# A change to a kernel

A Trainium2 kernel in Tile. Each change is traced through the code before it is run; then its result is given, and at the end why.

## The inputs

From the reference program:

~~~python
D_MODEL = 1024
BATCH = 1
SEQ = 2048
DEPTH = 1
DEC_BATCH = 8
DEC_SEQ = 4
PAST_LEN = 4096
PAGE_SIZE = 128
D_MIX = D_MODEL
N_HEADS_ATT = 8
HEAD_DIM = 64
D_ATT = N_HEADS_ATT * HEAD_DIM
N_GROUPS_SGU = 8
SGU_GROUP_DIM = 64
D_SGU = N_GROUPS_SGU * SGU_GROUP_DIM
CHUNK = 128
BRANCHES = ((128, 1), (512, 4), (2048, 16))
WINDOW = max(w for w, _ in BRANCHES)
Q_BLOCK = 128
N_BUCKETS = 32
MAX_DISTANCE = WINDOW
D_FF = -(-8 * D_MODEL // (3 * 256)) * 256
D_IN = 3 * D_ATT + 2 * D_SGU
EPS = 1e-6
NEG_INF = -1e30
kernel_name = "hymba_dilated_sgu_decoder_step"
_drawn_inputs = setup_inputs
def setup_inputs(seed: int = 0) -> dict:
    key = jax.random.key(seed)
    ks = jax.random.split(key, 20)
    wb = min(WINDOW, PAST_LEN)
    f32 = jnp.float32
    nrm = lambda k, shape: jax.random.normal(k, shape, dtype=f32)
    return {
        "x_prompt": nrm(ks[0], (BATCH, SEQ, D_MODEL)),
        "x_sample": nrm(ks[1], (DEC_BATCH, DEC_SEQ, D_MODEL)),
        "cache_k_win": nrm(ks[2], (DEPTH, DEC_BATCH, wb, N_HEADS_ATT, HEAD_DIM)),
        "cache_v_win": nrm(ks[3], (DEPTH, DEC_BATCH, wb, N_HEADS_ATT, HEAD_DIM)),
        "norm1_g": 1.0 + 0.02 * nrm(ks[4], (DEPTH, D_MODEL)),
        "w_in": nrm(ks[5], (DEPTH, D_MODEL, D_IN)) * D_MODEL ** -0.5,
        "sgu_ln_g": 1.0 + 0.02 * nrm(ks[6], (DEPTH, D_SGU)),
        "sgu_ln_b": 0.02 * nrm(ks[7], (DEPTH, D_SGU)),
        "sgu_w": nrm(ks[8], (DEPTH, N_GROUPS_SGU, CHUNK, CHUNK)) * CHUNK ** -0.5,
        "sgu_b": 1.0 + 0.02 * nrm(ks[9], (DEPTH, N_GROUPS_SGU, CHUNK)),
        "w_out": nrm(ks[10], (DEPTH, D_MIX, D_MODEL)) * D_MIX ** -0.5,
        "norm2_g": 1.0 + 0.02 * nrm(ks[11], (DEPTH, D_MODEL)),
        "w_gate": nrm(ks[12], (DEPTH, D_MODEL, D_FF)) * D_MODEL ** -0.5,
        "w_up": nrm(ks[13], (DEPTH, D_MODEL, D_FF)) * D_MODEL ** -0.5,
        "w_down": nrm(ks[14], (DEPTH, D_FF, D_MODEL)) * D_FF ** -0.5,
        "rel_bias": 0.5 * nrm(ks[15], (N_BUCKETS, N_HEADS_ATT)),
        "final_g": 1.0 + 0.02 * nrm(ks[16], (D_MODEL,)),
    }
def setup_inputs(seed=0):
    import zlib
    import numpy as np
    out = dict(_drawn_inputs(seed))
    spreads = {}
    factors = {'norm1_g': 2.871,
     'sgu_ln_g': 2.743,
     'sgu_ln_b': 2.849,
     'sgu_b': 4.716,
     'norm2_g': 4.571,
     'final_g': 2.854}
    for name, (base, spread) in spreads.items():
        noise = np.random.default_rng([zlib.crc32(name.encode()), seed]).standard_normal(out[name].shape)
        drawn = base * np.exp(spread * noise) if base else spread * noise
        out[name] = jnp.asarray(drawn.astype(out[name].dtype))
    for name, factor in factors.items():
        out[name] = (out[name] * factor).astype(out[name].dtype)
    return out
~~~

## The kernel

This version passes the check below. Parts that the changes do not touch are left out, as marked.

~~~python
import math
from contextlib import ExitStack
import numpy as np
import concourse.bass as bass
import concourse.tile as tile
from concourse import mybir
from concourse._compat import with_exitstack
from concourse.masks import make_identity
F32 = mybir.dt.float32
F32R = mybir.dt.float32r
AF = mybir.ActivationFunctionType
OP = mybir.AluOpType
AX = mybir.AxisListType
PSUM = bass.MemoryType.PSUM
DRAM = bass.MemoryType.DRAM
P = 128
T = 2048
NT = T // P
D = 1024
KD = D // P
H = 8
C = 64
DA = 512
FF = 2816
NF = FF // P
SB = 8
ST = 4
SR = SB * ST
WB = 2048
EPS = 1e-6
BIG = 3.0e38
SL = 352
def dap(t, offset, pattern):
    return bass.AP(tensor=t.tensor, offset=t.offset + offset, ap=pattern)
@with_exitstack
def hymba_step(ctx: ExitStack, tc: tile.TileContext, A: dict, O: dict):
    nc = tc.nc
    sync, act, dve, pool, pe = nc.sync, nc.scalar, nc.vector, nc.gpsimd, nc.tensor
    consts = ctx.enter_context(tc.tile_pool(name="consts", bufs=1))
    psum = ctx.enter_context(tc.tile_pool(name="psum", bufs=2, space=PSUM))
    dram = ctx.enter_context(tc.tile_pool(name="dram", bufs=1, space=DRAM))
    def ps_s():
        return psum.tile([P, 2, 512], F32, name="ps_s", tag="s", bufs=2)
    def ps_t():
        return psum.tile([P, 512], F32, name="ps_t", tag="t", bufs=2)
    def ps_o():
        return psum.tile([P, 512], F32, name="ps_o", tag="o", bufs=2)
    qk_d = dram.tile([2, 2, DA, T], F32, name="qk_d")
    v_d = dram.tile([T, H, 2, C], F32, name="v_d")
    cat_d = dram.tile([D, T], F32, name="cat_d")
    o_d = dram.tile([4, DA, T], F32, name="o_d")
    st_d = dram.tile([H, 2, T], F32, name="st_d")
    f_d = dram.tile([H, 2, T], F32, name="f_d")
    l12_d = dram.tile([H, 768], F32, name="l12_d")
# ... lines 55 to 60 stand in the diff
    make_identity(nc, ident)
    g1c = consts.tile([P, KD], F32, name="g1c")
    sync.dma_start(g1c, A["norm1_c"])
    bias_s = consts.tile([P, 3, 1, ST * H], F32, name="bias_s")
    cats = consts.tile([P, KD, 2 * SR], F32R, name="cats")
    def rstd_of(ss, n, rows, width, pl):
        v = pl.tile([P, width], F32, name="rs_v", tag="rs_v", bufs=4)
        r = pl.tile([P, width], F32, name="rs_r", tag="rs_r", bufs=4)
        dve.tensor_scalar(v[:rows], ss, 1.0 / n, EPS, op0=OP.mult, op1=OP.add)
        act.activation(r[:rows], v[:rows], AF.Sqrt)
        dve.reciprocal(r[:rows], r[:rows])
        dve.scalar_tensor_tensor(v[:rows], v[:rows], r[:rows], r[:rows], op0=OP.mult, op1=OP.mult)
        dve.tensor_scalar(v[:rows], v[:rows], -0.5, 1.5, op0=OP.mult, op1=OP.add)
        dve.tensor_mul(r[:rows], r[:rows], v[:rows])
        return r
    def sumsq(junk, x, out):
        dve.scalar_tensor_tensor(junk, x, 1.0, x, op0=OP.mult, op1=OP.mult, accum_out=out)
    def split_sb(hi, lo, src, eng_hi=None):
        if eng_hi is None:
            act.activation(hi, src, AF.Copy)
        else:
            eng_hi.tensor_copy(hi, src)
        pool.tensor_sub(lo, src, hi.bitcast(F32))
    with ExitStack() as es:
        wp = es.enter_context(tc.tile_pool(name="wp", bufs=10))
        xp = es.enter_context(tc.tile_pool(name="xp", bufs=2))
        ep = es.enter_context(tc.tile_pool(name="ep", bufs=2))
# ... lines 88 to 116 left out
        def norm1(tt):
            xn = ep.tile([P, D], F32, name="xn", tag="hl", bufs=2)
# ... lines 119 to 143 left out
        def load_x(g):
            xh = xp.tile([P, KD, 512], F32R, name="xh", tag="xh")
            xl = xp.tile([P, KD, 512], F32R, name="xl", tag="xl")
# ... lines 147 to 153 left out
        def load_w(col, k):
            wh = wp.tile([P, 512], F32R, name="wh", tag="wh")
            wl = wp.tile([P, 512], F32R, name="wl", tag="wl")
            w_ = raw()
# ... lines 158 to 160 left out
        def put_T(which, zn, tt):
            pt = ps_t()
# ... lines 163 to 166 left out
            p3 = pt.rearrange("p (a b) -> p a b", a=4)
# ... lines 168 to 257 left out
        def tables():
# ... lines 259 to 263 left out
            pt = ps_s()
# ... lines 265 to 272 left out
            pt = ps_o()
# ... lines 274 to 278 left out
            pt = ps_o()
# ... lines 280 to 287 left out
        def first(w):
            ps = [ps_s(), ps_s()]
            for k in range(KD):
                wh, wl = w[k]
                xh, xl = xT[0]
# ... lines 293 to 298 left out
        for half in range(2):
            for kind in "qkvgu":
# ... lines 301 to 312 left out
                for g in (2 * half, 2 * half + 1):
# ... lines 314 to 318 left out
                    if begin and g == 0:
                        ps = first(w)
# ... lines 321 to 323 left out
                    xh, xl = xT[g]
                    for j2 in range(2):
                        ps = ps_s()
                        for a in range(2):
                            j = 2 * j2 + a
                            js = slice(j * P, (j + 1) * P)
                            for k in range(KD):
                                wh, wl = w[k]
# ... lines 332 to 338 left out
                if half == 0:
                    ps = ps_o()
# ... lines 341 to 347 left out
        for _ in sattn:
            pass
    with ExitStack() as es:
        hp_ = es.enter_context(tc.tile_pool(name="heads", bufs=1))
        ap_ = es.enter_context(tc.tile_pool(name="attn", bufs=2))
        def load_head(h):
            d = {}
            rows = slice(h * C, (h + 1) * C)
            for nm, w_, parts in (("qh", 0, (0, 0)), ("ql", 0, (1, 1)), ("k", 1, (0, 1))):
                t_ = hp_.tile([P, T], F32R, name=nm, tag="qk", bufs=6)
# ... lines 358 to 360 left out
            vb = hp_.tile([P, NT, 2 * C], F32R, name="vb", tag="v", bufs=3)
# ... lines 362 to 364 left out
            b12 = hp_.tile([P, 640], F32, name="b12", tag="b12", bufs=2)
# ... lines 366 to 370 left out
        def band_scores(it):
# ... lines 372 to 375 left out
            s = ps_s().rearrange("p a b -> p (a b)")
            n1 = 3 if nk == 5 else nk
            c0 = 512 - n1 * P
            segs = [(c0, 512, k0 * P)]
            if nk > n1:
                segs.append((512, 512 + (nk - n1) * P, (k0 + n1) * P))
            qs = slice(n * P, (n + 1) * P)
            for z, q in ((0, "qh"), (1, "ql")):
                for a, b_, t0 in segs:
                    pe.matmul(s[:, a:b_], d[q][:, qs], d["k"][:, t0:t0 + b_ - a], start=(z == 0), stop=(z == 1))
            e = ap_.tile([P, 640], F32, name="e", tag="e", bufs=4)
            dve.tensor_tensor_reduce(e[:, 0:w], s[:, c0:c0 + w], d["b12"][:, 640 - w:640], 1.0, BIG,
                                     OP.add, OP.min, st[:, 0, n:n + 1])
            it.update(e=e, k0=k0, nk=nk, w=w)
        def band_exp(it):
            e, st, n, w = it["e"], it["st"], it["n"], it["w"]
            act.activation(e[:, 0:w], e[:, 0:w], AF.Exp, bias=st[:, 0, n:n + 1], scale=-1.0,
                           accum_out=st[:, 1, n:n + 1])
        def band_turn(it):
# ... lines 395 to 413 stand in the diff
        def band_values(it, part):
            grp, d, G = it["grp"], it["d"], it["n"] // 4
            if part == 0:
                grp["o"] = ps_o()
# ... lines 418 to 429 stand in the diff
            ob = ap_.tile([P, 512], F32, name="ob", tag="ob", bufs=2)
            act.activation(ob, it["grp"]["o"], AF.Copy)
            sync.dma_start(dap(o_d, h * C * T + G * 512, [[DA * T, 2], [T, C], [1, 512]]), ob)
        def strided_scores(it):
            d, st, r4 = it["d"], it["st"], it["n"]
            s = ps_s()[:, 0, :]
            e = ap_.tile([P, 4, P], F32, name="e3", tag="e3", bufs=4)
            for a in range(4):
                qs = bass.ds(r4 * 4 + a, P, step=NT)
                pe.matmul(s[:, a * P:(a + 1) * P], d["qh"][:, qs], d["k"][:, qs], start=True, stop=False)
                pe.matmul(s[:, a * P:(a + 1) * P], d["ql"][:, qs], d["k"][:, qs], start=False, stop=True)
            for a in range(4):
                r = r4 * 4 + a
                dve.tensor_tensor_reduce(e[:, a, :], s[:, a * P:(a + 1) * P], d["b3"], 1.0, BIG,
                                         OP.add, OP.min, st[:, 2, r:r + 1])
            pool.tensor_sub(e, e, st[:, 2, r4 * 4:r4 * 4 + 4].unsqueeze(2).broadcast_to([P, 4, P]))
# ... lines 446 to 448 left out
        def strided_turn(it):
            pt = ps_t()
# ... lines 451 to 467 left out
        def strided_out(it):
            r4, grp, h = it["n"], it["grp"], it["h"]
            if r4 == 0:
                grp["o3"] = ap_.tile([P, P, NT], F32, name="o3", tag="o3", bufs=1)
# ... lines 472 to 478 left out
        def stats(h, st):
            pt = ps_t()
            pe.transpose(pt[0:32, 0:P], st[:, 0:2, :].rearrange("p a b -> p (a b)"), ident)
            sc = ap_.tile([32, P], F32, name="sc", tag="sc")
            dve.tensor_copy(sc, pt[0:32, 0:P])
            sync.dma_start(dap(st_d, h * 2 * T, [[P, 32], [1, P]]), sc)
            s12[h] = ap_.tile([P, 2, NT], F32, name="s12", tag="s12")
            sync.dma_start(s12[h], dap(st_d, h * 2 * T, [[NT, P], [T, 2], [1, NT]]))
        def weights_a(h, st):
            f = ap_.tile([P, 3, NT], F32, name="f", tag="f")
            dve.tensor_tensor(f[:, 2, :], s12[h][:, 0, :], st[:, 2, :], op=OP.min)
            dve.tensor_sub(f[:, 0, :], f[:, 2, :], s12[h][:, 0, :])
            dve.tensor_sub(f[:, 1, :], f[:, 2, :], st[:, 2, :])
            act.activation(f[:, 0:2, :], f[:, 0:2, :], AF.Exp)
            return f
        def weights_b(h, st, f):
            m = f[:, 2, :]
            dd = ap_.tile([P, 2, NT], F32, name="dd", tag="dd")
            dve.tensor_mul(dd[:, 0, :], f[:, 0, :], s12[h][:, 1, :])
            dve.tensor_mul(dd[:, 1, :], f[:, 1, :], st[:, 3, :])
            dve.tensor_add(m, dd[:, 0, :], dd[:, 1, :])
# ... lines 500 to 519 stand in the diff
            for r4 in range(4):
                items.append(dict(kind="s", h=h, n=r4, grp=grp))
            for n in range(NT):
# ... lines 523 to 529 stand in the diff
        heads, sts, fs = {}, {}, {}
        def begin(h):
            heads[h] = load_head(h)
            sts[h] = ap_.tile([P, 4, NT], F32, name="st", tag="st", bufs=3)
        def scores(it):
            it.update(d=heads[it["h"]], st=sts[it["h"]])
            (strided_scores if it["kind"] == "s" else band_scores)(it)
        free_v = 0
        for x, it in enumerate(items):
            h, n = it["h"], it["n"]
            if x == 0:
                at(-1, "misc", begin, 0)
                at(-1, "misc", begin, 1)
            elif it["kind"] == "b" and n == 6 and 1 <= h < H - 1:
                at(x, "misc", begin, h + 1)
            at(x, "scores", scores, it)
            if it["kind"] == "s":
                at(x + 2, "exp", strided_exp, it)
                at(x + 3, "turn", strided_turn, it)
                at(x + 4, "low", strided_low, it)
                at(x + 4, "values", strided_values, it)
                at(x + 5, "out", strided_out, it)
            else:
                at(x + 1, "exp", band_exp, it)
# ... lines 554 to 749 stand in the diff
    S = sp.tile([P, 3, SB, ST * H], F32, name="S_s")
    dve.memset(S, 0.0)
    def unit(src, zi, u, b, t, tag):
        xf = x = sp.tile([P, DA], F32, name=tag, tag="kv", bufs=3)
        base = b * WB * DA
        if u == 0:
            n = NFAR + ST
            sync.dma_start(xf[0:NFAR], dap(src, base + t * DA, [[16 * DA, NFAR], [1, DA]]))
            sync.dma_start(xf[NFAR:n], dap(src, base + 1920 * DA, [[DA, ST], [1, DA]]))
        elif u == 1:
            n = NMID
            sync.dma_start(xf[0:n], dap(src, base + (1536 + t) * DA, [[4 * DA, n], [1, DA]]))
        else:
            n = P
            sync.dma_start(xf[0:P - ST], dap(src, base + 1924 * DA, [[DA, P - ST], [1, DA]]))
            sync.dma_start(xf[P - ST:P], zs_d[zi, b * ST:(b + 1) * ST, :])
        return x, n
    for b in range(SB):
        kn, nn = unit(A["cache_k"], 1, 2, b, 0, "kn")
# ... lines 769 to 784 left out
    for bg in range(2):
        pt = ps_t()
# ... lines 787 to 791 left out
        pp = sp.tile([P, 3 * P], F32, name="pp", tag="pp", bufs=1)
# ... lines 793 to 795 left out
        pt = ps_t()
# ... lines 797 to 800 left out
        for bi in range(4):
            b = bg * 4 + bi
            for u in range(2):
                hi = bass.AP(tensor=z0.tensor, offset=z0.offset + u * ST * 2 * SR, ap=[list(z0.ap[0]), [2 * SR + H, ST], [1, H]])
                lo = bass.AP(tensor=z0.tensor, offset=z0.offset + u * ST * 2 * SR + SR, ap=[list(z0.ap[0]), [2 * SR + H, ST], [1, H]])
# ... lines 806 to 808 left out
            src = pT[:, 2, bi].rearrange("p t h -> p (t h)")
# ... lines 810 to 813 left out
            for u, t in [(2, 0)] + [(u, t) for u in range(2) for t in range(ST)]:
# ... lines 815 to 820 left out
                last = (u == 1 and t == ST - 1)
# ... lines 822 to 852 left out
    b12 = ((128, 1), (512, 4))
# ... lines 854 to 904 left out
    arrays, A, O = {}, {}, {}
    for name, a in _arrays(inputs).items():
        arrays[f"in_{name}_dram"] = a
        A[name] = nc.dram_tensor(f"in_{name}_dram", a.shape, mybir.dt.from_np(a.dtype), kind="ExternalInput").ap()
    for name, shape in _OUT.items():
        O[name] = nc.dram_tensor(f"out_{name}_dram", shape, F32, kind="ExternalOutput").ap()
# ... lines 911 to 917 left out
~~~

## The check

Each version is built for the chip and then run in the instruction-level simulator with its race detector on. The run must end, and the outputs must be finite and agree with the reference within bounds. A version can fail by a data race, a semaphore race, a deadlock, NaN or inf, wrong values, a read of memory that it has not written, or a refusal by the build. The simulator fills memory that was never written with NaN and refuses most reads of bytes that still belong to an earlier tile. Tile gives a tile its slot at its first write; tiles of one tag take their slots in the order in which the code first writes them, while other ready work may be reordered; a deadlock over slots is found when the kernel is built.

## Change 1, to the kernel above

~~~diff
--- before.py
+++ after.py
@@ -55,6 +55,8 @@
     l3_d = dram.tile([H, 256], F32, name="l3_d")
     b12_d = dram.tile([H, P, 640], F32, name="b12_d")
     b3_d = dram.tile([H, P, P], F32, name="b3_d")
+    x1_d = dram.tile([T, D], F32, name="x1_d")
+    x1s_d = dram.tile([SR, D], F32, name="x1s_d")
     cs_d = dram.tile([SR, D], F32, name="cs_d")
     zs_d = dram.tile([3, SR, DA], F32, name="zs_d")
     ident = consts.tile([P, P], F32, name="ident")
@@ -395,19 +397,21 @@
             n, e, k0, nk, grp = it["n"], it["e"], it["k0"], it["nk"], it["grp"]
             G, j = n // 4, n % 4
             if j == 0:
-                grp["ph"] = ap_.tile([P, 8, 4, P], F32R, name="ph", tag="ph", bufs=2)
-                grp["pl"] = ap_.tile([P, 8, 4, P], F32R, name="pl", tag="pl", bufs=2)
+                grp["ph"] = ap_.tile([P, 20, P], F32R, name="ph", tag="ph", bufs=2)
+                grp["pl"] = ap_.tile([P, 20, P], F32R, name="pl", tag="pl", bufs=2)
             i0 = k0 - (4 * G - 4)
             it["lo"] = []
             for a in range(0, nk, 3):
                 m = min(3, nk - a)
                 pt = ps_t()
                 for i in range(m):
-                    pe.transpose(pt[:, i * P:(i + 1) * P], e[:, (a + i) * P:(a + i + 1) * P], ident)
+                    c0 = (a + m - 1 - i) * P
+                    pe.transpose(pt[:, i * P:(i + 1) * P], e[:, c0:c0 + P], ident)
                 p3 = pt[:, 0:m * P].rearrange("p (a b) -> p a b", a=m)
-                hh = grp["ph"][:, i0 + a:i0 + a + m, j, :]
+                s0 = (4 - (i0 + a + m - 1) + j) * 4 + j
+                hh = grp["ph"][:, s0:s0 + 4 * (m - 1) + 1:4, :]
                 act.activation(hh, p3, AF.Copy)
-                it["lo"].append((grp["pl"][:, i0 + a:i0 + a + m, j, :], p3, hh))
+                it["lo"].append((grp["pl"][:, s0:s0 + 4 * (m - 1) + 1:4, :], p3, hh))
         def low_parts(it):
             for lo, p, hi in it["lo"]:
                 dve.tensor_sub(lo, p, hi.bitcast(F32))
@@ -418,12 +422,12 @@
             o = grp["o"]
             order = [i for i in (4, 3, 5, 2, 6, 1, 7, 0) if 4 * G - 4 + i >= 0]
             L = len(order)
-            for x in range(part * L // 4, (part + 1) * L // 4):
+            for x in range(part * L // 3, (part + 1) * L // 3):
                 i = order[x]
                 j0, j1 = max(0, i - 4), min(3, i)
                 for z, pp in ((0, "ph"), (1, "pl")):
-                    pe.matmul(o[:, j0 * P:(j1 + 1) * P], d["vb"][:, 4 * G - 4 + i, :],
-                              grp[pp][:, i, j0:j1 + 1, :].rearrange("p a b -> p (a b)"),
+                    pe.matmul(o[:, j0 * P:(j1 + 1) * P].rearrange("p (a b) -> p a b", b=P), d["vb"][:, 4 * G - 4 + i, :],
+                              grp[pp][:, 16 - 4 * i + 5 * j0:16 - 4 * i + 5 * j1 + 1:5, :],
                               start=(x == 0 and z == 0), stop=(x == L - 1 and z == 1))
         def band_out(it):
             G, h = it["n"] // 4, it["h"]
@@ -500,20 +504,82 @@
             dve.reciprocal(m, m)
             dve.tensor_mul(f[:, 0:2, :], f[:, 0:2, :], m.unsqueeze(1).broadcast_to([P, 2, NT]))
             sync.dma_start(dap(f_d, h * 2 * T, [[NT, P], [T, 2], [1, NT]]), f[:, 0:2, :])
-        def merge(hp):
-            for ch in range(4):
-                t0 = ch * 512
-                x = ap_.tile([P, 4, 512], F32, name="mx", tag="mx", bufs=2)
-                sync.dma_start(x, dap(o_d, hp * P * T + t0, [[T, P], [DA * T, 4], [1, 512]]))
-                ff = ap_.tile([P, 2, 512], F32, name="mf", tag="mf", bufs=1)
-                for e in range(2):
-                    sync.dma_start(ff[e * C:(e + 1) * C], dap(f_d, (2 * hp + e) * 2 * T + t0, [[0, C], [T, 2], [1, 512]]))
-                pool.tensor_add(x[:, 0, :], x[:, 0, :], x[:, 1, :])
-                pool.tensor_add(x[:, 2, :], x[:, 2, :], x[:, 3, :])
-                pool.tensor_mul(x[:, 0, :], x[:, 0, :], ff[:, 0, :])
-                pool.tensor_mul(x[:, 2, :], x[:, 2, :], ff[:, 1, :])
-                pool.tensor_add(x[:, 0, :], x[:, 0, :], x[:, 2, :])
-                sync.dma_start(cat_d[hp * P:(hp + 1) * P, t0:t0 + 512], x[:, 0, :])
+        def merge(row, n, h0, engines):
+            m = 256
+            for ch in range(T // m):
+                eng = engines[ch % len(engines)]
+                t0 = ch * m
+                x = ap_.tile([P, 4, m], F32, name="mx", tag="mx", bufs=2)[0:n]
+                sync.dma_start(x, dap(o_d, row * T + t0, [[T, n], [DA * T, 4], [1, m]]))
+                ff = ap_.tile([P, 2, m], F32, name="mf", tag="mf", bufs=1)[0:n]
+                for e in range(n // C):
+                    sync.dma_start(ff[e * C:(e + 1) * C], dap(f_d, (h0 + e) * 2 * T + t0, [[0, C], [T, 2], [1, m]]))
+                eng.tensor_add(x[:, 0, :], x[:, 0, :], x[:, 1, :])
+                eng.tensor_add(x[:, 2, :], x[:, 2, :], x[:, 3, :])
+                eng.tensor_mul(x[:, 0, :], x[:, 0, :], ff[:, 0, :])
+                eng.tensor_mul(x[:, 2, :], x[:, 2, :], ff[:, 1, :])
+                eng.tensor_add(x[:, 0, :], x[:, 0, :], x[:, 2, :])
+                sync.dma_start(cat_d[row:row + n, t0:t0 + m], x[:, 0, :])
+        sgu = {}
+        def sgu_weights(half):
+            wh = ap_.tile([P, 4, 512], F32R, name="swh", tag="swh", bufs=1)
+            wl = ap_.tile([P, 4, 512], F32R, name="swl", tag="swl", bufs=1)
+            for k in range(4):
+                w_ = ap_.tile([P, 512], F32, name="sr", tag="sr", bufs=2)
+                sync.dma_start(w_, A["w_out"][DA + k * P:DA + (k + 1) * P, half * 512:(half + 1) * 512])
+                act.activation(wh[:, k, :], w_, AF.Copy)
+                pool.tensor_sub(wl[:, k, :], w_, wh[:, k, :].bitcast(F32))
+            sgu["w"] = (wh, wl)
+        def sgu_load(u):
+            half, tt = u // NT, u % NT
+            w_ = ap_.tile([P, 4, P], F32, name="sc_r", tag="sr", bufs=2)
+            sync.dma_start(w_, cat_d[DA:D, tt * P:(tt + 1) * P].rearrange("(k p) t -> p k t", p=P))
+            ch = ap_.tile([P, 4, P], F32R, name="sch", tag="sch", bufs=2)
+            cl = ap_.tile([P, 4, P], F32R, name="scl", tag="scl", bufs=2)
+            pool.tensor_copy(ch, w_)
+            pool.tensor_sub(cl, w_, ch.bitcast(F32))
+            x = ap_.tile([P, 512], F32, name="sx", tag="sx", bufs=2)
+            sync.dma_start(x, A["x_prompt"][tt * P:(tt + 1) * P, half * 512:(half + 1) * 512])
+            sgu[u] = dict(ch=ch, cl=cl, x=x)
+        def sgu_part(u, part):
+            s = sgu[u]
+            if part == 0:
+                s["o"] = ps_o()
+            wh, wl = sgu["w"]
+            k = part
+            pe.matmul(s["o"], s["ch"][:, k, :], wh[:, k, :], start=(k == 0), stop=False)
+            pe.matmul(s["o"], s["ch"][:, k, :], wl[:, k, :], start=False, stop=False)
+            pe.matmul(s["o"], s["cl"][:, k, :], wh[:, k, :], start=False, stop=(k == 3))
+        def sgu_out(u):
+            half, tt = u // NT, u % NT
+            s = sgu.pop(u)
+            dve.tensor_add(s["x"], s["x"], s["o"])
+            sync.dma_start(x1_d[tt * P:(tt + 1) * P, half * 512:(half + 1) * 512], s["x"])
+        def sgu_sample(half):
+            hs = slice(half * 512, (half + 1) * 512)
+            if half == 0:
+                pt = ps_t()
+                for a in range(2):
+                    catn = ap_.tile([SR, 512], F32, name="catn", tag="sxc", bufs=1)
+                    sync.dma_start(catn, cs_d[:, a * 512:(a + 1) * 512])
+                    for k in range(4):
+                        pe.transpose(pt[:, (a * 4 + k) * SR:(a * 4 + k + 1) * SR], catn[:, k * P:(k + 1) * P],
+                                     ident[0:SR, 0:SR])
+                pt3 = pt[:, 0:KD * SR].rearrange("p (k t) -> p k t", k=KD)
+                act.activation(cats[:, :, 0:SR], pt3, AF.Copy)
+                dve.tensor_sub(cats[:, :, SR:2 * SR], pt3, cats[:, :, 0:SR].bitcast(F32))
+            x = ap_.tile([SR, 512], F32, name="sxs", tag="sxs", bufs=1)
+            sync.dma_start(x, A["x_sample"][:, hs])
+            ps = ps_t()
+            for k in range(4):
+                for z in range(2):
+                    pe.matmul(ps[0:2 * SR], cats[:, 4 + k, :], sgu["w"][z][:, k, :], start=(k == 0 and z == 0),
+                              stop=(k == 3 and z == 1))
+            dve.tensor_add(x, x, ps[0:SR])
+            tmp = ap_.tile([SR, 512], F32, name="sxt", tag="sxc", bufs=1)
+            act.activation(tmp, ps[SR:2 * SR], AF.Copy)
+            dve.tensor_add(x, x, tmp)
+            sync.dma_start(x1s_d[:, hs], x)
         items = []
         for h in range(H):
             grp = {}
@@ -523,7 +589,7 @@
                 if n % 4 == 0:
                     grp = {}
                 items.append(dict(kind="b", h=h, n=n, grp=grp))
-        PH = {k: i for i, k in enumerate(("exp", "low", "scores", "turn", "values", "out", "misc"))}
+        PH = {k: i for i, k in enumerate(("early", "exp", "low", "scores", "turn", "values", "out", "misc"))}
         events = []
         def at(step, phase, fn, *args):
             events.append((step, PH[phase], len(events), fn, args))
@@ -554,196 +620,305 @@
                 at(x + 2, "turn", band_turn, it)
                 at(x + 3, "low", low_parts, it)
                 if n % 4 == 3:
-                    for part in range(4):
+                    for part in range(3):
                         at(x + 3 + part, "values", band_values, it, part)
-                    at(x + 7, "out", band_out, it)
+                    at(x + 6, "early", band_out, it)
                 if n == NT - 1:
                     at(x + 3, "misc", lambda h=h: stats(h, sts[h]))
                     at(x + 8, "misc", lambda h=h: fs.update({h: weights_a(h, sts[h])}))
                     at(x + 9, "misc", lambda h=h: weights_b(h, sts[h], fs[h]))
-                    if h % 2 == 1:
-                        at(x + 10, "misc", merge, h // 2)
-        with tc.manual_schedule(engines={mybir.EngineType.PE, mybir.EngineType.DVE, mybir.EngineType.Activation}):
-            for _, _, _, fn, args in sorted(events, key=lambda v: v[:3]):
-                fn(*args)
+                    if h % 2 == 1 and h < H - 2:
+                        at(x + 10, "misc", merge, (h - 1) * C, P, h - 1, [pool])
+                    elif h >= H - 2:
+                        at(x + 10, "misc", merge, h * C, C, h, [pool] if h == H - 2 else [dve, pool, dve, dve])
+        x, u = 3, 0
+        last = len(items) + 4
+        at(-1, "misc", sgu_weights, 0)
+        at(2, "misc", sgu_sample, 0)
+        NB = 24
+        spots = [x for x, it in enumerate(items) if it["kind"] == "b" and it["n"] in (3, 7, 11)]
+        x0 = 0
+        for u in range(2 * NT):
+            if u == NT:
+                at(x0 + 8, "misc", sgu_weights, 1)
+                at(x0 + 8, "misc", sgu_sample, 1)
+            tail = u >= NB
+            x0 = last + u - NB if tail else spots[u]
+            at(x0, "misc", sgu_load, u)
+            for part in range(4):
+                at(x0 + 1 if tail else x0 + (5, 6, 6, 7)[part], "values", sgu_part, u, part)
+            at(x0 + 2 if tail else x0 + 8, "early", sgu_out, u)
+        ctx.enter_context(tc.manual_schedule(engines={mybir.EngineType.PE, mybir.EngineType.DVE, mybir.EngineType.Activation,
+                                                      mybir.EngineType.Pool}))
+        for _, _, _, fn, args in sorted(events, key=lambda v: v[:3]):
+            fn(*args)
     with ExitStack() as es:
-        fc = es.enter_context(tc.tile_pool(name="fc", bufs=1))
-        fw = es.enter_context(tc.tile_pool(name="fw", bufs=5))
-        fx = es.enter_context(tc.tile_pool(name="fx", bufs=2))
+        fw = es.enter_context(tc.tile_pool(name="fw", bufs=2, reuse_waits="tile"))
+        fx = es.enter_context(tc.tile_pool(name="fx", bufs=2, reuse_waits="tile"))
+        fc = es.enter_context(tc.tile_pool(name="fc", bufs=1, reuse_waits="tile"))
         TB = 8 * P + SR
+        FC = 2
         def fraw():
             return fw.tile([P, 1024], F32, name="fr", tag="fr", bufs=2)
         def wtile(tag, bufs):
             return (fw.tile([P, 1024], F32R, name=tag + "h", tag=tag + "h", bufs=bufs),
                     fw.tile([P, 1024], F32R, name=tag + "l", tag=tag + "l", bufs=bufs))
         pieces = [(src, dst, b, q) for src, dst in (("cache_k", "ks"), ("cache_v", "vs")) for b in range(SB) for q in range(8)]
-        def roll(n):
-            for src, dst, b, q in pieces[:n]:
-                r0, r1 = q * 256, min((q + 1) * 256, WB - ST)
-                sync.dma_start(O[dst][b, r0:r1, :], A[src][b, ST + r0:ST + r1, :])
+        def roll(ins, n):
+            with tc.issue_after(ins.ins):
+                for src, dst, b, q in pieces[:n]:
+                    r0, r1 = q * 256, min((q + 1) * 256, WB - ST)
+                    sync.dma_start(O[dst][b, r0:r1, :], A[src][b, ST + r0:ST + r1, :])
             del pieces[:n]
-        for blk, (b0, b1) in enumerate(((0, 8), (8, 16))):
-            nt = b1 - b0
-            lastb = b1 == NT
-            TW = nt * P
-            xh = fc.tile([P, KD, TB], F32R, name="xh2", tag="xh2")
-            xl = fc.tile([P, KD, TB], F32R, name="xl2", tag="xl2")
-            acc = [fc.tile([P, D], F32, name="acc%d" % i, tag="acc%d" % i) for i in range(nt)]
-            rows = [P] * nt
-            g2 = fc.tile([P, D], F32, name="g2", tag="g")
-            sync.dma_start(g2, dap(A["norm2_g"], 0, [[0, P], [1, D]]))
-            if lastb:
-                acc.append(fc.tile([2 * SR, D], F32, name="accs", tag="accs"))
-                rows.append(SR)
-                catn = fx.tile([SR, D], F32, name="catn", tag="xn2", bufs=2)
-                sync.dma_start(catn, cs_d)
+        clock = [0]
+        due, seq = {}, []
+        def later(n, fn, *args):
+            due[clock[0] + n, len(seq)] = (fn, args)
+            seq.append(0)
+        def tick():
+            clock[0] += 1
+            while due and min(due)[0] <= clock[0]:
+                fn, args = due.pop(min(due))
+                fn(*args)
+        gate = {}
+        def load_gate(f):
+            fs = slice(f * P, (f + 1) * P)
+            gate[f] = []
+            for src in (A["w_gate"], A["w_up"]):
+                wh, wl = wtile("g", 4)
+                w_ = fraw()
+                ins = sync.dma_start(w_.rearrange("p (k c) -> p k c", k=KD), src[:, fs].rearrange("(k p) c -> p k c", p=P))
+                roll(ins, 1)
+                split_sb(wh, wl, w_)
+                gate[f].append((wh, wl))
+        def load_down(f):
+            dh, dl = wtile("d", 2)
+            w_ = fraw()
+            ins = sync.dma_start(w_, A["w_down"][f * P:(f + 1) * P, :])
+            roll(ins, 1)
+            split_sb(dh, dl, w_, eng_hi=dve)
+            return dh, dl
+        class Block:
+            pass
+        def block(b0, b1):
+            B = Block()
+            B.b0, B.nt = b0, b1 - b0
+            B.lastb = b1 == NT
+            B.rows = [P] * B.nt + ([SR] if B.lastb else [])
+            B.acc = {}
+            B.wo = {}
+            B.cat = {}
+            return B
+        def load_acc(B, i):
+            if B.rows[i] == P:
+                B.acc[i] = fc.tile([P, D], F32, name="acc%d" % i, tag="acc%d" % i)
+                t0 = (B.b0 + i) * P
+                sync.dma_start(B.acc[i], x1_d[t0:t0 + P, :])
+            else:
+                B.acc[i] = fc.tile([2 * SR, D], F32, name="accs", tag="accs")
+                dve.memset(B.acc[i][SR:2 * SR], 0.0)
+                sync.dma_start(B.acc[i][0:SR], x1s_d)
+        def load_wo(B, half):
+            for k2 in range(2):
+                wh, wl = wtile("g", 4)
+                w_ = fraw()
+                sync.dma_start(w_.rearrange("p (a c) -> p a c", a=2),
+                               A["w_out"][k2 * 2 * P:(k2 + 1) * 2 * P, half * 512:(half + 1) * 512].rearrange("(a p) c -> p a c", p=P))
+                split_sb(wh, wl, w_)
+                for a in range(2):
+                    B.wo[half, 2 * k2 + a] = (wh[:, a * 512:(a + 1) * 512], wl[:, a * 512:(a + 1) * 512])
+        def load_cat(B, i):
+            ch = fx.tile([P, 2, 4, P], F32R, name="ch", tag="hh", bufs=3)
+            cl = fx.tile([P, 2, 4, P], F32R, name="cl", tag="hl", bufs=3)
+            w_ = fraw().rearrange("p (a k t) -> p a k t", a=2, k=4)
+            for a in range(2):
+                t0 = (B.b0 + i + a) * P
+                sync.dma_start(w_[:, a], cat_d[0:DA, t0:t0 + P].rearrange("(k p) t -> p k t", p=P))
+            split_sb(ch, cl, w_)
+            for a in range(2):
+                B.cat[i + a] = (ch[:, a], cl[:, a])
+        def out_unit(B, i, half):
+            tick()
+            hs = slice(half * 512, (half + 1) * 512)
+            ps = ps_o()
+            if B.rows[i] == P:
+                ch, cl = B.cat[i]
+                for k in range(4):
+                    wh, wl = B.wo[half, k]
+                    pe.matmul(ps, ch[:, k, :], wh, start=(k == 0), stop=False)
+                    pe.matmul(ps, ch[:, k, :], wl, start=False, stop=False)
+                    pe.matmul(ps, cl[:, k, :], wh, start=False, stop=(k == 3))
+                dve.tensor_add(B.acc[i][:, hs], B.acc[i][:, hs], ps)
+            else:
+                for k in range(4):
+                    for z in range(2):
+                        pe.matmul(ps[0:2 * SR], cats[:, k, :], B.wo[half, k][z], start=(k == 0 and z == 0),
+                                  stop=(k == 3 and z == 1))
+                tmp = fx.tile([SR, 512], F32, name="tmp", tag="sg", bufs=2)
+                act.activation(tmp, ps[SR:2 * SR, :], AF.Copy)
+                dve.tensor_add(B.acc[i][0:SR, hs], B.acc[i][0:SR, hs], ps[0:SR])
+                dve.tensor_add(B.acc[i][0:SR, hs], B.acc[i][0:SR, hs], tmp)
+            if half == 1:
+                later(1, norm2_a, B, i)
+        def rms_a(B, i):
+            n = B.rows[i]
+            xn = fx.tile([P, D], F32, name="xn2", tag="xn2", bufs=2)
+            s1 = fx.tile([P, 3], F32, name="s1", tag="s1", bufs=4)
+            act.activation(xn[:n], B.acc[i][:n], AF.Square, accum_out=s1[:n, 0:1])
+            return xn, s1
+        def rms_b(s1, n):
+            dve.tensor_scalar(s1[:n, 1:2], s1[:n, 0:1], 1.0 / D, EPS, op0=OP.mult, op1=OP.add)
+            act.activation(s1[:n, 2:3], s1[:n, 1:2], AF.Sqrt)
+        def rms_c(s1, n):
+            v, r = s1[:n, 1:2], s1[:n, 2:3]
+            dve.reciprocal(r, r)
+            dve.scalar_tensor_tensor(v, v, r, r, op0=OP.mult, op1=OP.mult)
+            dve.tensor_scalar(v, v, -0.5, 1.5, op0=OP.mult, op1=OP.add)
+            dve.tensor_mul(r, r, v)
+            return r
+        def norm2_a(B, i):
+            n = B.rows[i]
+            xn, s1 = rms_a(B, i)
+            rms_b(s1, n)
+            later(1, norm2_b, B, i, xn, s1)
+        def norm2_b(B, i, xn, s1):
+            n = B.rows[i]
+            r = rms_c(s1, n)
+            dve.scalar_tensor_tensor(xn[:n], B.acc[i][:n], r, B.g2[:n], op0=OP.mult, op1=OP.mult)
+            later(1, norm2_c, B, i, xn)
+        def norm2_c(B, i, xn):
+            n = B.rows[i]
+            for kk in range(2):
                 pt = ps_t()
+                for k in range(4):
+                    c0 = (kk * 4 + k) * P
+                    pe.transpose(pt[:, k * P:k * P + n], xn[:n, c0:c0 + P], ident[:n, :n])
+                p3 = pt.rearrange("p (k t) -> p k t", k=4)[:, :, 0:n]
+                hh = B.xh[:, kk * 4:kk * 4 + 4, i * P:i * P + n]
+                act.activation(hh, p3, AF.Copy)
+                dve.tensor_sub(B.xl[:, kk * 4:kk * 4 + 4, i * P:i * P + n], p3, hh.bitcast(F32))
+        def gate_unit(B, f, a, b):
+            n = b - a
+            (gh, gl), (uh, ul) = gate[f]
+            hh, hl, hs_ = B.h[f % FC]
+            ps = ps_s()
+            for q_, (wh, wl) in enumerate(((gh, gl), (uh, ul))):
                 for k in range(KD):
-                    pe.transpose(pt[:, k * SR:(k + 1) * SR], catn[:, k * P:(k + 1) * P], ident[0:SR, 0:SR])
-                pt3 = pt[:, 0:KD * SR].rearrange("p (k t) -> p k t", k=KD)
-                act.activation(cats[:, :, 0:SR], pt3, AF.Copy)
-                dve.tensor_sub(cats[:, :, SR:2 * SR], pt3, cats[:, :, 0:SR].bitcast(F32))
-            def norm2(i):
-                a, n = acc[i], rows[i]
-                xn = fx.tile([P, D], F32, name="xn2", tag="xn2", bufs=2)
-                s1 = fx.tile([P, 1], F32, name="s1", tag="s1", bufs=2)
-                sumsq(xn[:n], a[:n], s1[:n])
-                r = rstd_of(s1[:n], D, n, 1, fx)
-                dve.scalar_tensor_tensor(xn[:n], a[:n], r[:n], g2[:n], op0=OP.mult, op1=OP.mult)
-                for kk in range(2):
-                    pt = ps_t()
-                    for k in range(4):
-                        c0 = (kk * 4 + k) * P
-                        pe.transpose(pt[:, k * P:k * P + n], xn[:n, c0:c0 + P], ident[:n, :n])
-                    p3 = pt.rearrange("p (k t) -> p k t", k=4)[:, :, 0:n]
-                    hh = xh[:, kk * 4:kk * 4 + 4, i * P:i * P + n]
-                    act.activation(hh, p3, AF.Copy)
-                    dve.tensor_sub(xl[:, kk * 4:kk * 4 + 4, i * P:i * P + n], p3, hh.bitcast(F32))
-            for i in range(nt):
-                t0 = (b0 + i) * P
-                sync.dma_start(acc[i], A["x_prompt"][t0:t0 + P, :])
-            if lastb:
-                sync.dma_start(acc[nt][0:SR], A["x_sample"])
-                dve.memset(acc[nt][SR:2 * SR], 0.0)
+                    if k % 4 == 0:
+                        tick()
+                    ks = slice(k * P, (k + 1) * P)
+                    pe.matmul(ps[:, q_, 0:n], wh[:, ks], B.xh[:, k, a:b], start=(k == 0), stop=False)
+                    pe.matmul(ps[:, q_, 0:n], wh[:, ks], B.xl[:, k, a:b], start=False, stop=False)
+                    pe.matmul(ps[:, q_, 0:n], wl[:, ks], B.xh[:, k, a:b], start=False, stop=(k == KD - 1))
+            sg = fx.tile([P, 512], F32, name="sg", tag="sg", bufs=2)
+            act.activation(sg[:, 0:n], ps[:, 0, 0:n], AF.Silu)
+            dve.tensor_mul(sg[:, 0:n], sg[:, 0:n], ps[:, 1, 0:n])
+            m = min(b, B.nt * P) - a
+            split_sb(hh[:, a:a + m], hl[:, a:a + m], sg[:, 0:m], eng_hi=dve)
+            if m < n:
+                split_sb(hs_[:, 0:SR], hs_[:, SR:2 * SR], sg[:, m:n], eng_hi=dve)
+        def down_unit(B, wd, i):
+            tick()
+            nr = P if B.rows[i] == P else 2 * SR
             for half in range(2):
-                hs = slice(half * 512, (half + 1) * 512)
-                wo = []
-                for k2 in range(4):
-                    wh, wl = wtile("g", 4)
-                    w_ = fraw()
-                    sync.dma_start(w_.rearrange("p (a c) -> p a c", a=2),
-                                   A["w_out"][k2 * 2 * P:(k2 + 1) * 2 * P, hs].rearrange("(a p) c -> p a c", p=P))
-                    split_sb(wh, wl, w_)
+                cs = slice(half * 512, (half + 1) * 512)
+                ps = ps_o()
+                for z in range(FC):
+                    dh, dl = wd[z]
+                    hh, hl, hs_ = B.h[z]
+                    if B.rows[i] == P:
+                        ts = slice(i * P, (i + 1) * P)
+                        ops = ((hh[:, ts], dh), (hh[:, ts], dl), (hl[:, ts], dh))
+                    else:
+                        ops = ((hs_, dh), (hs_, dl))
+                    for y, (l_, r_) in enumerate(ops):
+                        pe.matmul(ps[0:nr], l_, r_[:, cs], start=(z == 0 and y == 0),
+                                  stop=(z == FC - 1 and y == len(ops) - 1))
+                dve.tensor_add(B.acc[i][0:nr, cs], B.acc[i][0:nr, cs], ps[0:nr])
+        def final_a(B, i):
+            n = B.rows[i]
+            if n == SR:
+                tm2 = fx.tile([SR, D], F32, name="tm2", tag="xn2", bufs=2)
+                act.activation(tm2, B.acc[i][SR:2 * SR], AF.Copy)
+                dve.tensor_add(B.acc[i][0:SR], B.acc[i][0:SR], tm2)
+            y, s1 = rms_a(B, i)
+            rms_b(s1, n)
+            later(1, final_b, B, i, y, s1)
+        def final_b(B, i, y, s1):
+            n = B.rows[i]
+            r = rms_c(s1, n)
+            dve.scalar_tensor_tensor(y[:n], B.acc[i][:n], r, B.gf[:n], op0=OP.mult, op1=OP.mult)
+            if n == P:
+                t0 = (B.b0 + i) * P
+                sync.dma_start(O["yp"][t0:t0 + P, :], y)
+            else:
+                sync.dma_start(O["ys"], y[0:SR])
+        blocks = [block(0, 8), block(8, 16)]
+        gates_ = {}
+        def gains(B):
+            B.g2 = fc.tile([P, D], F32, name="g2", tag="g2")
+            sync.dma_start(B.g2, dap(A["norm2_g"], 0, [[0, P], [1, D]]))
+            B.gf = fc.tile([P, D], F32, name="gf", tag="gf")
+            sync.dma_start(B.gf, dap(A["final_g"], 0, [[0, P], [1, D]]))
+        gains(blocks[0])
+        blocks[1].g2, blocks[1].gf = blocks[0].g2, blocks[0].gf
+        load_wo(blocks[0], 0)
+        load_wo(blocks[0], 1)
+        for i in range(8):
+            load_acc(blocks[0], i)
+        load_cat(blocks[0], 0)
+        for bi, B in enumerate(blocks):
+            B.xh = fc.tile([P, KD, TB], F32R, name="xh2", tag="xh2")
+            B.xl = fc.tile([P, KD, TB], F32R, name="xl2", tag="xl2")
+            for i in range(0, B.nt, 2):
+                if i + 2 < B.nt:
+                    load_cat(B, i + 2)
+                for half in range(2):
                     for a in range(2):
-                        wo.append((wh[:, a * 512:(a + 1) * 512], wl[:, a * 512:(a + 1) * 512]))
-                for i in range(len(acc)):
-                    ps = ps_o()
-                    if rows[i] == P:
-                        t0 = (b0 + i) * P
-                        ch = fx.tile([P, KD, P], F32R, name="ch", tag="hh", bufs=3)
-                        cl = fx.tile([P, KD, P], F32R, name="cl", tag="hl", bufs=2)
-                        w_ = fraw().rearrange("p (k t) -> p k t", k=KD)
-                        sync.dma_start(w_, cat_d[:, t0:t0 + P].rearrange("(k p) t -> p k t", p=P))
-                        split_sb(ch, cl, w_)
-                        for k in range(KD):
-                            wh, wl = wo[k]
-                            pe.matmul(ps, ch[:, k, :], wh, start=(k == 0), stop=False)
-                            pe.matmul(ps, ch[:, k, :], wl, start=False, stop=False)
-                            pe.matmul(ps, cl[:, k, :], wh, start=False, stop=(k == KD - 1))
-                        dve.tensor_add(acc[i][:, hs], acc[i][:, hs], ps)
-                    else:
-                        for k in range(KD):
-                            for z in range(2):
-                                pe.matmul(ps[0:2 * SR], cats[:, k, :], wo[k][z], start=(k == 0 and z == 0),
-                                          stop=(k == KD - 1 and z == 1))
-                        tmp = fx.tile([SR, 512], F32, name="tmp", tag="sg", bufs=2)
-                        act.activation(tmp, ps[SR:2 * SR, :], AF.Copy)
-                        dve.tensor_add(acc[i][0:SR, hs], acc[i][0:SR, hs], ps[0:SR])
-                        dve.tensor_add(acc[i][0:SR, hs], acc[i][0:SR, hs], tmp)
-                    if half == 1:
-                        norm2(i)
-            ncol = TW + (SR if lastb else 0)
-            step = 512 if ncol == TW else SL
+                        out_unit(B, i + a, half)
+            if B.lastb:
+                for half in range(2):
+                    out_unit(B, B.nt, half)
+            load_gate(0)
+            ncol = B.nt * P + (SR if B.lastb else 0)
+            step = SL if B.lastb else 512
             slices = [(a, a + step) for a in range(0, ncol, step)]
-            FC = 2
-            for f0 in range(0, NF, FC):
-                hT, wd = [], []
-                for f in range(f0, f0 + FC):
-                    fs = slice(f * P, (f + 1) * P)
-                    gh, gl = wtile("g", 4)
-                    uh, ul = wtile("g", 4)
-                    dh, dl = wtile("d", 2)
-                    for wh, wl, src in ((gh, gl, A["w_gate"]), (uh, ul, A["w_up"])):
-                        w_ = fraw()
-                        ins = sync.dma_start(w_.rearrange("p (k c) -> p k c", k=KD), src[:, fs].rearrange("(k p) c -> p k c", p=P))
-                        with tc.issue_after(ins.ins):
-                            roll(1)
-                        split_sb(wh, wl, w_)
-                    w_ = fraw()
-                    ins = sync.dma_start(w_, A["w_down"][fs, :])
-                    with tc.issue_after(ins.ins):
-                        roll(1)
-                    split_sb(dh, dl, w_, eng_hi=dve)
-                    wd.append((dh, dl))
-                    hh = fx.tile([P, 8 * P], F32R, name="hh", tag="hh", bufs=3)
-                    hl = fx.tile([P, TB], F32R, name="hl", tag="hl", bufs=2)
-                    hs_ = None
-                    if lastb:
-                        hs_ = fx.tile([P, 2 * SR], F32R, name="hs", tag="hs", bufs=3)
-                    hT.append((hh, hl, hs_))
-                    for a, b in slices:
-                        n = b - a
-                        ps = ps_s()
-                        for q_, (wh, wl) in enumerate(((gh, gl), (uh, ul))):
-                            for k in range(KD):
-                                ks = slice(k * P, (k + 1) * P)
-                                pe.matmul(ps[:, q_, 0:n], wh[:, ks], xh[:, k, a:b], start=(k == 0), stop=False)
-                                pe.matmul(ps[:, q_, 0:n], wh[:, ks], xl[:, k, a:b], start=False, stop=False)
-                                pe.matmul(ps[:, q_, 0:n], wl[:, ks], xh[:, k, a:b], start=False, stop=(k == KD - 1))
-                        sg = fx.tile([P, 512], F32, name="sg", tag="sg", bufs=2)
-                        act.activation(sg[:, 0:n], ps[:, 0, 0:n], AF.Silu)
-                        dve.tensor_mul(sg[:, 0:n], sg[:, 0:n], ps[:, 1, 0:n])
-                        m = min(b, TW) - a
-                        split_sb(hh[:, a:a + m], hl[:, a:a + m], sg[:, 0:m], eng_hi=dve)
-                        if m < n:
-                            split_sb(hs_[:, 0:SR], hs_[:, SR:2 * SR], sg[:, m:n], eng_hi=dve)
-                for i in range(len(acc)):
-                    for half in range(2):
-                        cs = slice(half * 512, (half + 1) * 512)
-                        ps = ps_o()
-                        for z in range(FC):
-                            dh, dl = wd[z]
-                            hh, hl, hs_ = hT[z]
-                            if rows[i] == P:
-                                ts = slice(i * P, (i + 1) * P)
-                                ops = ((hh[:, ts], dh), (hh[:, ts], dl), (hl[:, ts], dh))
-                                out = ps
-                            else:
-                                ops = ((hs_, dh), (hs_, dl))
-                                out = ps[0:2 * SR]
-                            for y, (l_, r_) in enumerate(ops):
-                                pe.matmul(out, l_, r_[:, cs], start=(z == 0 and y == 0),
-                                          stop=(z == FC - 1 and y == len(ops) - 1))
-                        nr = P if rows[i] == P else 2 * SR
-                        dve.tensor_add(acc[i][0:nr, cs], acc[i][0:nr, cs], ps[0:nr])
-            gf = fc.tile([P, D], F32, name="gf", tag="g")
-            sync.dma_start(gf, dap(A["final_g"], 0, [[0, P], [1, D]]))
-            for i in range(len(acc)):
-                a, n = acc[i], rows[i]
-                if n == SR:
-                    tm2 = fx.tile([SR, D], F32, name="tm2", tag="xn2", bufs=2)
-                    act.activation(tm2, a[SR:2 * SR], AF.Copy)
-                    dve.tensor_add(a[0:SR], a[0:SR], tm2)
-                y = fx.tile([P, D], F32, name="y", tag="xn2", bufs=2)
-                s1 = fx.tile([P, 1], F32, name="s1f", tag="s1", bufs=2)
-                sumsq(y[:n], a[:n], s1[:n])
-                r = rstd_of(s1[:n], D, n, 1, fx)
-                dve.scalar_tensor_tensor(y[:n], a[:n], r[:n], gf[:n], op0=OP.mult, op1=OP.mult)
-                if n == P:
-                    t0 = (b0 + i) * P
-                    sync.dma_start(O["yp"][t0:t0 + P, :], y)
-                else:
-                    sync.dma_start(O["ys"], y[0:SR])
+            wd = {}
+            for f in range(NF):
+                if f % FC == 0:
+                    B.h = []
+                    for z in range(FC):
+                        hh = fx.tile([P, 8 * P], F32R, name="hh", tag="hh", bufs=3)
+                        hl = fx.tile([P, 8 * P], F32R, name="hl", tag="hl", bufs=3)
+                        hs_ = fx.tile([P, 2 * SR], F32R, name="hs", tag="hs", bufs=4) if B.lastb else None
+                        B.h.append((hh, hl, hs_))
+                if f + 1 < NF:
+                    load_gate(f + 1)
+                wd[f % FC] = load_down(f)
+                for a, b in slices:
+                    gate_unit(B, f, a, b)
+                if f % FC == FC - 1:
+                    end = f == NF - 1
+                    nb = blocks[bi + 1] if end and bi + 1 < len(blocks) else None
+                    if nb:
+                        load_wo(nb, 0)
+                        load_wo(nb, 1)
+                        load_cat(nb, 0)
+                    for i in range(len(B.rows)):
+                        down_unit(B, wd, i)
+                        if end:
+                            later(1, final_a, B, i)
+                            if nb:
+                                later(3, load_acc, nb, i)
+            if B.lastb:
+                for _ in range(4):
+                    tick()
+            elif nb:
+                later(2, load_acc, nb, 8)
+        roll_rest = pieces
+        for src, dst, b, q in roll_rest:
+            r0, r1 = q * 256, min((q + 1) * 256, WB - ST)
+            sync.dma_start(O[dst][b, r0:r1, :], A[src][b, ST + r0:ST + r1, :])
 def sample_attention(tc, nc, A, sp, ps_t, zs_d, cs_d, bias_s, ident):
     sync, act, dve, pool, pe = nc.sync, nc.scalar, nc.vector, nc.gpsimd, nc.tensor
     NFAR, NMID = 96, 96
~~~

### Trace

1. Hunks in order.
 - H1: new DRAM tiles `x1_d`, `x1s_d`.
 - H2: `ph`/`pl` become [P, 20, P] with a strided slot index; transposes are taken in reverse.
 - H3: `band_values` in 3 parts with a step-5 moving operand.
 - H4: `merge` in 256-column chunks, per head for the last two heads; new `sgu_*` functions with tags swh, swl, sr, sch, scl, sx, sxc, sxs, and PSUM tags o and t.
 - H5: phase "early" is added.
 - H6: `band_out` moves to x+6 "early"; sgu events are added; `manual_schedule` now covers Pool too and lasts to the end of the kernel. The output and FFN stage is rewritten around `tick`/`later`.

2. H2 index. Slot for key block i and query j is (4-i+j)*4+j. With i from j to j+4 this runs 0..19. For a=0, m=3, `s0` belongs to i0+2, and the i-th transpose takes column (a+m-1-i)*P, which is block i0+2-i at slot s0+4i. At j=3 the last slot is 16+3=19, so the slice end is 20. The write matches the read in H3: 16-4i+5j. For i=7 (j=3) that is 3; for i=0 (j=0) it is 16. Are unwritten slots read for G=0? `order` keeps only i>=4, and j0=i-4 makes j>=i-4, so each was written. Closed.

3. H3 parts. L=8 splits 0-2, 2-5, 5-8; L=4 splits 0-1, 1-2, 2-4. Every x is covered, and x=0 is i=4, j 0..3, which starts the whole bank.

4. PSUM tag o, two slots. For a band ending at x0, `o` is written at x0+3 and copied out at x0+6 early. sgu writes at x0+5 and drains at x0+8 early. The next band writes at x0+7, after x0+6; the next sgu at x0+9, after x0+8. In the tail, parts come at x0+1 and the drain at x0+2 early, before the next part's values phase. No cycle on this tag from printed users; the lines of `strided_values` are left out.

5. SBUF tags of sgu. At spacing 4, load u+2 comes at x0+8 misc, after parts at x0+7 and `sgu_out` at x0+8 early: two slots of sch, scl and sx suffice. `sgu_weights(1)` follows the last part of u=15 (+7) and precedes part 0 of u=16 (+9).

6. PSUM tag t, two slots (`ps_t` bufs=2). `band_turn` with nk=5 runs a=0 (m=3) and a=3 (m=2): two `ps_t` tiles. Both are kept in `it["lo"]` as `p3`, and their last readers are `dve.tensor_sub(lo, p, hi.bitcast(F32))` in `low_parts`, at x+3 "low". The turn is at x+2. So from the turn phase of a step until the low phase of the next, both slots are held. Does anything in "misc" between them want a `ps_t`?
 - `stats` at x+3 misc for n=15: the band's low phase has run that step, and the next items are strided, whose first turn is one step later. No slot is held there.
 - `sgu_sample(0)` at step 2 misc: items 0..3 are strided and first turn at step 3. Both slots are free; its `pt` and then `ps` fit.
 - `sgu_sample(1)`: at u == NT, `x0` still holds the value of u=15, spots[15]. Spots are three per head, so index 15 is head 5, n=3. Each head has 4 strided and then 16 band items, so x=100+4+3=107, and the event is at step 115 misc.

7. Step 115 by hand. Phase low: item 112's `low_parts` frees its two tiles. Phase turn: x+2=115 gives item 113, band n=9. The line setting nk is left out, but `e` is 640 wide, `n1 = 3 if nk == 5` appears, and 20 = 5x4 slots are provided, so an interior n has nk=5. Two `ps_t` tiles are written and both remain in `it["lo"]`; item 113's `low_parts` is at step 116. Phase misc, step 115: `sgu_weights(1)`, then `sgu_sample(1)`. Its half is 1, so the transpose block is skipped, and `ps = ps_t()` is first written by `pe.matmul(ps[0:2 * SR], ...)`. It needs a third slot where there are two.

8. Could the scheduler let item 113's `low_parts` go first? The `manual_schedule` lists PE, DVE, Activation and Pool, so the DVE issues in the written order. `sgu_sample(1)` writes `dve.tensor_add(x, x, ps[0:SR])` before the step-116 `dve.tensor_sub(lo, p, ...)`. That add needs the matmul, the matmul needs a slot, and the slot needs the `tensor_sub` queued behind the add. The cycle is closed: PE matmul, slot of tag t, DVE `low_parts`, DVE add, PE matmul. Activation's copies into `ph` ran before and do not release `p3` alone. A different tag does not help either, since `ps_t` fixes tag "t".

9. Remaining places, `tick`/`later`. `norm2_c(7)` in block 0 is emitted at the third tick of the first gate unit, before the second slice reads columns 512 up. In block 1, sample columns 1024..1055 are read in the third slice, after `norm2_c(8)`. `xn2` holds at most two live tiles; `final_b(7)` is registered before `final_a(8)`. `load_acc(nb, i)` comes at +3, after `final_b` at +2. These hold.

10. FFN tags. gh/gl: gates f and f+1 fill 4 slots, and `load_gate(f+2)` is written after `gate_unit(f)`. hh/hl: at the block end, `load_cat(nb, 0)` takes the third slot while the pair is live. Space: fc 112640 + fw 57344 + fx about 38016 + constants 2976 = 210976 bytes, under the about 208 KiB that the Trainium skill's SBUF page gives as the usable size. For the attention pools, hidden tags prevent a total; printed growth is 2048 bytes (mx, mf, ph and pl shrink).

11. Weighing. Index, value and tick changes hold as traced. One fault stands: `sgu_sample(1)` at step 115 asks for a `ps_t` while both slots wait on a later DVE instruction. Written order fixes it on every schedule, and slot cycles are found when the kernel is built. The forecast is a deadlock over the slots of tag "t".

Verdict before the run: it deadlocks (chance of passing: 8 in 100).

### Result

The version deadlocked.

~~~text
DeadlockException: Deadlock detected!
Tile qh_9898 (needed by I-9899, InstDMACopy from kernel.py::361) is waiting for a slot of tag 'qk' of pool 'heads' (bufs=6); all of that tag's slots are held by k_8564, k_9173, qh_8558, qh_9167, ql_8561, ql_9170.
Tile vb_9907 (needed by I-9908, InstDMACopy from kernel.py::364) is waiting for a slot of tag 'v' of pool 'heads' (bufs=3); all of that tag's slots are held by vb_8567, vb_9176, vp_9178.
Tile b12_9911 (needed by I-9912, InstDMACopy from kernel.py::368) is waiting for a slot of tag 'b12' (without tag= or offset=, a tile's tag is its name) of pool 'heads' (bufs=2); all of that tag's slots are held by b12_8571, b12_9180.
Tile mf_9799 (needed by I-9800, InstDMACopy from kernel.py::516) is waiting for a slot of tag 'mf' (without tag= or offset=, a tile's tag is its name) of pool 'attn' (bufs=1); all of that tag's slots are held by mf_9788.
Tile ps_t_9345 (needed by I-9346, InstMatmult from kernel.py::576) is waiting for a slot of tag 't' of pool 'psum' (bufs=2); all of that tag's slots are held by ps_t_9310, ps_t_9315.
Tile sx_9744 (needed by I-9745, InstDMACopy from kernel.py::542) is waiting for a slot of tag 'sx' (without tag= or offset=, a tile's tag is its name) of pool 'attn' (bufs=2); all of that tag's slots are held by sx_9212, sx_9365.
Tile sc_r_10056 (needed by I-10057, InstDMACopy from kernel.py::536) is waiting for a slot of tag 'sr' of pool 'attn' (bufs=2); all of that tag's slots are held by sc_r_9738, sc_r_9937.
If the tiles on a line above must be live at the same time, raise bufs= for their tag or give some of them another tag.
  line 1086, in kernel: with tile.TileContext(nc) as tc:
~~~

## Trying a fix

Steps 6 to 8 found it: `ps_t_9345`, needed by the matmul I-9346, is `sgu_sample(1)`'s `ps`; holders `ps_t_9310` and `ps_t_9315` are item 113's transposes. The repair must place the call between a "low" phase and the following "turn".

~~~diff
--- before.py
+++ after.py
@@ -642,5 +642,5 @@
             if u == NT:
                 at(x0 + 8, "misc", sgu_weights, 1)
-                at(x0 + 8, "misc", sgu_sample, 1)
+                at(x0 + 9, "scores", sgu_sample, 1)
             tail = u >= NB
             x0 = last + u - NB if tail else spots[u]
~~~

At step 116 item 113's `low_parts` precedes "scores", so both slots of tag "t" can be freed without anything queued behind the sample matmul; both readers of `ps` then precede item 114's turn. `sgu_weights(1)` still comes first, at step 115, and its weights stay live to the end. No tile or byte is added. A fault in the left-out lines, or in the rewritten FFN, may still show, but its printed slot orders hold. Chance of passing: 84 in 100.

The patched version passed the check.

The run confirms that moving the one call cures the fault for the check; the patched version was not run on a chip. Nothing of the change is given up: `sgu_sample(1)` still stands after item 113's turn and before item 114's, but now follows item 113's `low_parts` instead of preceding it. The try's "must" is too strong: it fits moving this call while both slots of "t" are held, but a tile of another tag is another way out, which was not run. `sgu_sample(0)` stays in "misc" at step 2 and needs no mending, as the first turn, a strided one, comes at step 3. No hunk was tested alone.

## Why change 1 failed

Neither an instruction that waits for a tile's slot nor one that depends on it may stand, on an ordered engine, ahead of the instructions that free that slot. Here the dependent one is the DVE's `dve.tensor_add(x, x, ps[0:SR])`; the waiting matmul itself is on PE. This follows from the phase order and the fixed engine order of `manual_schedule`. Before the change, the printed "misc" phase took a slot of 't' only in `stats`, which follows its own band's "low" in a step without a turn.

On a chip. The build stops while the instructions are being ordered, so no program exists and nothing reaches a chip.

The trace in hindsight. Steps 6 to 8 decided it, and their count holds: 20 items a head, `sgu_sample(1)` between a "turn" and the next "low". Step 8's remark that a different tag does not help is too strong: by the printed lines a slot of tag "o" is free at step 115 "misc", after `sgu_out` of u=15, so a tile from `ps_o` would not have waited for item 113. The first run settles step 7's doubt: the line setting `nk` is left out, yet both slots are shown as held. Step 4 left `strided_values` open and step 10 could form no attention-pool total; the patched version passed, so neither hid a fault that the check can see.

To carry over. When a helper that takes a slot of a tile pool is inserted into a hand-ordered schedule, list which tiles of that tag are live at its exact phase. If too few slots are free, check that the instructions freeing the slots it needs do not stand, on any ordered engine, behind an instruction that waits for those slots, directly or through another instruction.
